# A change to a kernel

A Trainium2 kernel in raw Bass. Each change is traced through the code before it is run; then its result is given, and at the end why.

## The inputs

From the reference program:

~~~python
D_MODEL = 1024
BATCH = 1
SEQ = 128
DEPTH = 1
DEC_BATCH = 1
DEC_SEQ = 512
PAST_LEN = 128
GRID_W = 64
EPS = 1e-6
HY_CH = 512
HY_SHORT = 3
HY_EMB = 33
HY_FILT_HID = 64
HY_MIN_DECAY = math.log(1e-2) / 1.5
HY_MAX_DECAY = math.log(1e-2) / 0.3
GLA_HEADS = 4
GLA_DK = 64
GLA_DV = 128
GLA_KEY = GLA_HEADS * GLA_DK
GLA_VAL = GLA_HEADS * GLA_DV
GLA_RANK = 16
GLA_GATE_NORM = 16.0
GLA_CHUNK = 64
MIX_W = HY_CH + GLA_VAL
IN_COLS = 3 * HY_CH + 2 * GLA_KEY + 2 * GLA_VAL + 2 * GLA_RANK
PEER_HEADS = 8
PEER_NKEYS = 128
PEER_EXPERTS = PEER_NKEYS * PEER_NKEYS
PEER_DQ = 256
PEER_TOPK = 16
PEER_BLOCK = 128
kernel_name = "hyena_gla_peer_diffusion_step"
~~~

The reference program's inputs, by name, type and shape:

~~~text
x_prompt: float32 [1, 128, 1024]
x_sample: float32 [1, 512, 1024]
state_gla: float32 [1, 1, 2, 4, 64, 128]
c: float32 [1, 1024]
c_ctx: float32 [1024]
w_ada: float32 [1, 1024, 6144]
b_ada: float32 [1, 6144]
norm_pre1: float32 [1, 1024]
norm_post1: float32 [1, 1024]
norm_pre2: float32 [1, 1024]
norm_post2: float32 [1, 1024]
w_in: float32 [1, 1024, 3104]
hy_conv_w: float32 [1, 3, 1536]
hy_conv_b: float32 [1, 1536]
hf_w1: float32 [1, 33, 64]
hf_b1: float32 [1, 64]
hf_w2: float32 [1, 64, 64]
hf_b2: float32 [1, 64]
hf_w3: float32 [1, 64, 1024]
hf_freq: float32 [1, 64]
hy_bias: float32 [1, 512]
gla_w2_f: float32 [1, 16, 256]
gla_b_f: float32 [1, 256]
gla_w2_b: float32 [1, 16, 256]
gla_b_b: float32 [1, 256]
gla_norm: float32 [1, 128]
w_out: float32 [1, 1024, 1024]
peer_wq: float32 [1, 1024, 2048]
peer_keys: float32 [1, 8, 2, 128, 128]
peer_u: float32 [1, 16384, 1024]
peer_v: float32 [1, 16384, 1024]
~~~

## The kernel

This version passes the check below. Parts that the changes do not touch are left out, as marked.

~~~python
import math
from contextlib import ExitStack
import numpy as np
import concourse.bass as bass
from concourse import mybir
ALU = mybir.AluOpType
ACT = mybir.ActivationFunctionType
AX_X = mybir.AxisListType.X
F32 = mybir.dt.float32
F32R = mybir.dt.float32r
U32 = mybir.dt.uint32
U16 = mybir.dt.uint16
BF16 = mybir.dt.bfloat16
P = 128
D = 1024
KD = D // P
LP, LS = 128, 512
T = LP + LS
TH = T // 2
NT = T // P
HY = 512
CT = HY // P
SHORT = 3
ROW = 64
EMB, HID = 33, 64
DK, DV, HEADS = 64, 128, 4
RANK = 16
LRB = 32
LRM = LRB + RANK
GATE_NORM = 16.0
EPS = 1e-6
W_V, W_OG, W_QK, W_LR = 2048, 2560, 1536, 3072
PH, NKEYS, TOPK = 8, 128, 16
HP = 2 * PH
HK = PH * TOPK
NBLK = 128
KiB = 1024
NEG = -3.0e38
C_BADA = 0
# ... lines 40 to 43 left out
C_CW = C_POST2 + KD
C_CB = C_CW + SHORT * 3 * CT
C_HB = C_CB + 3 * CT
C_GB = C_HB + CT
C_ALL = C_GB + 4
NADA = 12
ADA_1, ADA_2 = 4, 10
TD = T - P
NTD = TD // P
TU = NT - 1
TA = TD - P
BLK_A = 52
NB_B = 16
QB = P // 4 // NB_B
TB = 4 * QB
BLK_C = BLK_A + NTD * NB_B
RING = 8
R2 = 4
GSLOT = 4
THALF = P // 2
NHALF = TD // THALF
POOL_FROM = 24
NDOT = 2 * HK
U_LAST = 44
DOTS_B = 2
DOTS_C = 1
GELU_U = U_LAST + 1
TURN_U = U_LAST + 2
TURN_BANK = (BLK_A + TURN_U + 2) % 4
def dots_before(n):
    m = n - BLK_A
    if m <= U_LAST:
        return -(-HK * m // (U_LAST + 1))
    if n <= BLK_C:
        return HK + DOTS_B * (m - U_LAST - 1)
    d = dots_before(BLK_C)
    if n <= NBLK:
        return d + DOTS_C * (n - BLK_C)
    return min(NDOT, d + DOTS_C * (NBLK - BLK_C) + 5 * (n - NBLK) // 3)
def dots_at(n):
    return range(dots_before(n), dots_before(n + 1))
GELU_P = next(n for n in range(NBLK) if dots_before(NBLK + n) == NDOT) + 1
V_FROM = GELU_P + 2
def values_before(n):
    return max(0, -(-HK * (n - V_FROM) // (NBLK - V_FROM)))
def values_at(n):
    return range(values_before(n), values_before(n + 1))
T_EARLY = 4
CAND = [(0, 2, 16), (2, 2, 8), (4, 4, 4), (8, 8, 2)]
NCAND = sum(na * nb for _, na, nb in CAND)
MIX_ORDER = [("mix", 0), ("mix", 1), ("mix", 2), ("turn", 0), ("mix", 3), ("turn", 1), ("mix", 4), ("turn", 2),
             ("turn", 3), ("ada", 10), ("turn", 4), ("ada", 11)]
KD_1 = 2
CG = 32
KV_ORDER = [(0, "f"), (0, "b"), (1, "f"), (4, "b"), (2, "f"), (3, "b"), (3, "f"), (2, "b")]
def seq_of(tile):
    return 0 if tile == 0 else 1
def bass_hybrid_layer(nc, x, cvec, w_ada, w_in, w_out, w_q, cols, hfcols, hf_w1, hf_w2, hf_w3,
                      gla_w2, gnorm, state, keys_t, u_t, u_rows, v_tab, zfeat, decay, tab_fwd, tab_inv, tab_p,
                      masks, ident_d, iota_d, out, out_state):
    a_dram = nc.dram_tensor("gelu_scratch", [P, NBLK, TA], F32, kind="Internal").ap()
    g_dram = nc.dram_tensor("gate_scratch", [NHALF, P, NBLK, THALF], F32, kind="Internal").ap()
    x_dram = nc.dram_tensor("residual_scratch", [T, D], F32, kind="Internal").ap()
    ctx = ExitStack()
    with ctx:
        base = 16 * KiB + 256
        def at(name, kib, shape, dt=F32):
            return nc.alloc_sbuf_tensor_at(name, shape, dt, offset=int(base + kib * KiB))
        def sem(name):
            return ctx.enter_context(nc.semaphore(name))
# ... lines 114 to 147 left out
        o_sb = at("o_sb", 148, [P, NT, 512])
        osq = at("osq", 146, [P, HEADS, DV])
        lr_sb = at("lr_sb", 178, [LRM, T])
        mix_sb = at("mix_sb", 148, [P, NT, D])
        diag = at("diag", 168, [P, 2, 512])
        sq_scr = at("sq_scr", 172, [P, D])
        h2T = at("h2T", 128, [P, KD, T])
        scores = at("scores", 148, [P, NT, HP, NKEYS])
        keysT = at("keysT", 188, [P, HP, NKEYS])
        qbuf = at("qbuf", 28, [P, 2, T])
        qwhi = at("qwhi", 128, [P, 2, KD, 128], F32R)
        qwlo = at("qwlo", 136, [P, 2, KD, 128], F32R)
        srep = at("srep", 201, [P, NKEYS])
        crep = at("crep", 128, [P, NCAND])
        cand = at("cand", 129, [P, PH, NCAND])
        oneh = at("oneh", 132, [P, HK, 16])
        cols_hk = at("cols_hk", 28, [P, 3, TD])
        uraw = at("uraw", 80, [P, 4, KD, 128])
        uhi = at("uhi", 96, [P, 2, KD, 128], F32R)
        ulo = at("ulo", 104, [P, 2, KD, 128], F32R)
        aout = at("aout", 112, [P, 4, TA])
        eA = at("eA", 122, [P, RING, 128])
        eB = at("eB", 126, [P, 2, TB, 128])
        gst = at("gst", 139, [P, 2, 128, 64])
        ugat = at("ugat", 0, [P, GSLOT, D])
        junk = at("junk", 134, [P, D])
        h2row = [at("h2row_u", 36, [P, D]), at("h2row_p", 16, [P, D])]
        h2turn = at("h2turn", 144, [P, D])
        idxs = at("idxs", 118, [P, 2, HK], U32)
        dots = at("dots", 119, [P, 2, HK])
        gate_s = at("gate_s", 120, [P, 2, HK])
        vraw = [at(f"vraw{b}", k, [P, D]) for b, k in enumerate((122, 126, 130, 28))]
        ain = [at(f"ain{b}", k, [P, R2, TA]) for b, k in enumerate((139, 96))]
# ... lines 181 to 184 left out
        vlo = at("vlo", 187, [P, R2, D], F32R)
        vgat = at("vgat", 40, [P, GSLOT, D])
        y0 = at("y0", 56, [P, D])
        x1b = at("x1b", 60, [P, NT, D])
        yout = at("yout", 80, [P, NT, D])
        place = [203 * KiB]
        def small(name, shape, dt=F32):
            n = int(np.prod(shape[1:])) * 4
            t = nc.alloc_sbuf_tensor_at(name, shape, dt, offset=base + place[0])
            place[0] += (n + 31) // 32 * 32
            return t
        ident = small("ident", [P, 128])
        iota = small("iota", [P, 128])
# ... lines 198 to 211 left out
        hbend = at("hbend", 201, [P, 4, NT])
        mask = at("mask", 201.25, [P, 2, 128])
        hfc = at("hfc", 202.25, [HID, 3])
        fw1 = at("fw1", 197, [EMB, HID])
        fw2 = at("fw2", 197.5, [HID, HID])
        modrow = at("modrow", 36, [P, 2, 512])
        zf = at("zf", 60, [EMB, T])
        ft = at("ft", 64, [HID, 2, T])
        gw2 = at("gw2", 183, [LRM, 256])
        gnrow = at("gnrow", 202.5, [P, 128])
        st_out = at("st_out", 196, [P, 2, 2, 128])
        sval = at("sval", 196, [P, NT, HP, 16])
        sidx = at("sidx", 33, [P, NT, HP, 16], U16)
        selw = at("selw", 188, [P, NT, 3, HK])
        work = at("work", 140, [P, 10, HK])
        itopf = at("itopf", 145, [P, HP, 16])
        ps = ctx.enter_context(nc.psum_tensor("ps", [P, 8, 512], F32))
        order = ["fa_p", "fa_s", "ada0", "fb_p", "fb_s", "ada1", "adc0", "ada2"]
        order += [f"fc{t}{d}" for t in range(NT) for d in "fb"]
        order += ["adc1", "ada3", "adc2", "adc3"]
        order += [f"kd{f}{d}" for f in range(KD_1) for d in "cs"]
        order += ["tr1_p0", "tr1_p1"] + [f"tr1_{k}" for k in range(KD)]
        order += [f"kd{f}{d}" for f in range(KD_1, NT) for d in "cs"]
        order += [f"hy{c}{s}" for c in range(3 * CT) for s in "ps"]
        order += [f"v{t}" for t in range(NT)]
        order += [f"zt{t}" for t in range(NT)]
        order += [f"zd{f}{d}" for f in range(NT) for d in "cs"]
        order += ["lrp", "lrs"]
        order += [f"yi{c}{s}" for c in range(CT) for s in "ps"]
        order += [f"qk{c}{s}" for c in range(4) for s in "ps"]
        order += [f"la{j}{s}" for j in range(4) for s in "ps"]
        order += ["ada4", "ada5", "og0", "og1", "adc4", "adc5", "ada6", "ada7", "og2", "og3", "og4", "adc6", "adc7"]
        order += [f"kT{c}" for c in range(NT)]
# ... lines 245 to 253 left out
        order += ["adc10", "adc11"] + [f"h{x}{h}" for x in "up" for h in range(2)]
        for h in range(HP):
            order += [f"q{h}p", f"q{h}s"]
            if h == 0:
                order += [f"gr1{s}{h_}" for s in range(2) for h_ in range(2)]
            else:
                order += [f"sc{h-1}p", f"sc{h-1}s"]
        order += [f"sc{HP-1}p", f"sc{HP-1}s"]
        unit = {u: n for n, u in enumerate(order)}
        assert len(unit) == len(order)
        bank_full = sem("bank_full")
        drained = [sem(f"drained{b}") for b in range(8)]
        def bank(u, a=0, b=512):
            return ps[:, unit[u] % 8, a:b]
        def wait_bank_free(eng, u):
            if unit[u] >= 8:
                eng.wait_ge(drained[unit[u] % 8], unit[u] // 8)
        def wait_unit(eng, u):
            eng.wait_ge(bank_full, unit[u] + 1)
        def drain_of(u):
            return drained[unit[u] % 8]
        def wait_drained(eng, u):
            eng.wait_ge(drained[unit[u] % 8], unit[u] // 8 + 1)
# ... lines 277 to 343 left out
        def last_unit(l):
            kind, i = l
            if kind == "ada":
                return f"ada{i}"
            if kind == "out":
                return f"mx{i // 512}{NT - 1}"
            if kind == "q":
                return f"q{i // P + 3}s"
            return {0: "hy3s", 512: "hy7s", 1024: "hy11s", W_V: f"v{NT - 1}", W_OG: f"og{NT - 1}", W_QK: "qk3s"}[i]
        def wtile(l):
            return wring[:, wslot[l] % 3]
        def wait_w(eng, l):
            eng.wait_ge(w_landed[wslot[l] % 3], 16 * (wslot[l] // 3 + 1))
        scols = slice(LP, T)
        def seq_cols(s):
            return (0, LP) if s == "p" else (LP, T)
# ... lines 360 to 375 left out
        ulo_ready = sem("ulo_ready")
# ... lines 377 to 381 left out
        cl_full = sem("cl_full")
        cl_drained = sem("cl_drained")
# ... lines 384 to 406 left out
        def loop(eng, n, body, *more):
            body(0, True, *more)
            with eng.Fori(1, n) as it:
                body(it, False, *more)
        def y_bank(t):
            return (2 + 2 * t) % 8
        block = ctx.enter_context(nc.Block())
        @block.sync
        def _(sp_):
            def small_load(dst, src, s):
                sp_.dma_start(dst, src).then_inc(s, 16)
# ... lines 418 to 425 left out
            def load_w(l):
                kind, i = l
                n = wslot[l]
                if n >= 3:
                    wait_unit(sp_, last_unit(loads[n - 3]))
                src, c0 = {"ada": (w_ada, 512 * i), "in": (w_in, i), "out": (w_out, i), "q": (w_q, i)}[kind]
                sp_.dma_start(wtile(l), src.rearrange("(k p) n -> p k n", p=P)[:, :, c0:c0 + 512]
                              ).then_inc(w_landed[n % 3], 16)
# ... lines 434 to 469 left out
            def load_u(n, slot):
                sp_.dma_start(uraw[:, slot], u_t[bass.ds(n, 1)].rearrange("o p k e -> p (o k) e")
                              ).then_inc(u_landed[slot], 16)
            def store_a(n, slot):
                sp_.wait_ge(gelu_done, n + 1)
                sp_.dma_start(a_dram[:, bass.ds(n, 1), :].rearrange("p o t -> p (o t)"), aout[:, slot]
                              ).then_inc(a_stored[slot], 16)
# ... lines 477 to 479 left out
            def step_a(it, first):
                for b in range(4):
                    n = it * 4 + b
                    store_a(n, b)
                    sp_.wait_ge(uhi_ready, n + 1)
                    sp_.wait_ge(ulo_ready, n + 1)
                    load_u(n + 4, b)
            loop(sp_, BLK_A // 4, step_a)
            HALF = NB_B // 2
            def store_g(c, half, part_):
                ii = slice(64 * part_, 64 * part_ + 64)
                sp_.dma_start(g_dram[bass.ds(c, 1)].rearrange("o p i t -> (o p) i t")[:, ii], gst[:, half, ii]
                              ).then_inc(g_stored[half], 16)
            def step_b(it, first):
                for b in range(NB_B):
                    n = it * NB_B + b + BLK_A
                    store_a(n, b % 4)
                    sp_.wait_ge(uhi_ready, n + 1)
                    sp_.wait_ge(ulo_ready, n + 1)
                    load_u(n + 4, b % 4)
                    if b == 0 and not first:
# ... lines 501 to 509 left out
            def load_2(n):
                b = n % R2
                if n >= R2:
                    sp_.wait_ge(vhi_ready, n - R2 + 1)
                    sp_.wait_ge(vlo_ready, n - R2 + 1)
                sp_.dma_start(vraw[b][:], v_tab[n * P:(n + 1) * P, :]).then_inc(v_landed[b], 16)
            def load_gates(m):
                if m >= 2:
                    sp_.wait_ge(w_ready, R2 * (m - 1))
                sp_.dma_start(ain[m % 2][:].rearrange("p i t -> p (i t)"),
                              a_dram[:, R2 * m:R2 * (m + 1), :].rearrange("p i t -> p (i t)")).then_inc(a_landed[m % 2], 16)
                if m >= 2:
                    sp_.wait_ge(wlo_ready, R2 * (m - 1))
                sp_.dma_start(gin[m % 2][:].rearrange("p c i t -> p c (i t)"),
                              g_dram[:, :, R2 * m:R2 * (m + 1), :].rearrange("c p i t -> p c (i t)")).then_inc(g_landed[m % 2], 16)
            for n in range(BLK_C, NBLK):
                store_a(n, n % 4)
                if n + 4 < NBLK:
                    sp_.wait_ge(uhi_ready, n + 1)
                    sp_.wait_ge(ulo_ready, n + 1)
                    load_u(n + 4, n % 4)
                if n == BLK_C + 2:
# ... lines 532 to 534 left out
                if n == BLK_C + 6:
                    for b in range(2):
                        sp_.wait_ge(g_stored[b], 32 * NTD)
                    for b in range(4):
                        sp_.wait_ge(a_stored[b], 16 * (BLK_C // 4))
# ... lines 540 to 554 left out
        def _(pe):
            def rows(t):
                return slice(t * P, (t + 1) * P)
            def transposes(u, pieces):
                wait_bank_free(pe, u)
                for j, a in enumerate(pieces):
                    last = pe.transpose(bank(u, j * P, (j + 1) * P), a, ident[:])
                last.then_inc(bank_full, 1)
            def both(up, us, m, pieces, wait=None):
                wait_bank_free(pe, up)
                wait_bank_free(pe, us)
                n = len(pieces)
                for j, (w, ap, as_) in enumerate(pieces):
                    p_ = pe.matmul(bank(up, 0, LP)[0:m], w, ap, start=(j == 0), stop=(j == n - 1))
                    s_ = pe.matmul(bank(us)[0:m], w, as_, start=(j == 0), stop=(j == n - 1))
                    if j == n - 1:
                        p_.then_inc(bank_full, 1)
                s_.then_inc(bank_full, 1)
            def ada(i):
                u = f"ada{i}"
                wait_w(pe, ("ada", i))
                wait_bank_free(pe, u)
                for k in range(KD):
                    g = k % 4
                    last = pe.matmul(bank(u)[CG * g:CG * (g + 1)], cs[:, k, :], wtile(("ada", i))[:, k, :],
                                     start=(k < 4), stop=(k >= KD - 4))
                last.then_inc(bank_full, 1)
            def ada_cols(i):
                u = f"adc{i}"
                pe.wait_ge(modrow_ready, i + 1)
                wait_bank_free(pe, u)
                for c in range(4):
                    last = pe.matmul(bank(u, 2 * c, 2 * c + 2), modrow[:, i % 2, c * P:(c + 1) * P], pick[:], start=True, stop=True)
                last.then_inc(bank_full, 1)
# ... lines 589 to 610 left out
            def spectrum(name, a_c, a_s, f0=0, f1=NT):
                for f in range(f0, f1):
                    for j, (d, a) in enumerate((("c", a_c), ("s", a_s))):
                        u = f"{name}{f}{d}"
                        wait_bank_free(pe, u)
                        if f == 0:
                            last = pe.matmul(bank(u), tabp[:, j], a(0), start=True, stop=True)
                        else:
                            for t in range(4):
                                last = pe.matmul(bank(u), tab[:, t, j, (f - 1) * P:f * P], a(1 + t),
                                                 start=(t == 0), stop=(t == 3))
                        last.then_inc(bank_full, 1)
# ... lines 623 to 640 left out
            def by_token(name, l, tiles=range(NT)):
                wait_w(pe, l)
                for t in tiles:
                    u = f"{name}{t}"
                    wait_bank_free(pe, u)
                    for k in range(KD):
                        last = pe.matmul(bank(u), hT[:, k, rows(t)], wtile(l)[:, k, :], start=(k == 0), stop=(k == KD - 1))
                    last.then_inc(bank_full, 1)
# ... lines 649 to 659 left out
            for c in range(CT):
# ... lines 661 to 663 left out
                pe.matmul(bank(up, 0, LP), Yc[:, 0, cc], tabp[:, 2], start=True, stop=False)
                pe.matmul(bank(up, 0, LP), Yn[:, 0, cc], tabp[:, 3], start=False, stop=True).then_inc(bank_full, 1)
                wait_bank_free(pe, us)
                for f in range(4):
# ... lines 668 to 737 left out
            def gate_rows(g):
                for n in range(4):
                    u = f"gr{g}{n // 2}{n % 2}"
                    pe.wait_ge(diag_ready, 4 * g + n + 1)
                    wait_bank_free(pe, u)
                    pe.matmul(bank(u), ones_m[:], diag[:, n % 2], start=True, stop=True).then_inc(bank_full, 1)
# ... lines 744 to 773 left out
            def key_scores(h):
                wait_drained(pe, f"q{h}p")
                wait_drained(pe, f"q{h}s")
                wait_bank_free(pe, f"sc{h}p")
                pe.matmul(bank(f"sc{h}p", 0, NKEYS), qbuf[:, h % 2, 0:LP], keysT[:, h, :], start=True, stop=True
                          ).then_inc(bank_full, 1)
                wait_bank_free(pe, f"sc{h}s")
                for t in range(1, NT):
                    last = pe.matmul(bank(f"sc{h}s", (t - 1) * NKEYS, t * NKEYS), qbuf[:, h % 2, rows(t)],
                                     keysT[:, h, :], start=True, stop=True)
                last.then_inc(bank_full, 1)
            def three_parts(ua, ub, whi_, wlo_):
                wait_bank_free(pe, ua)
                wait_bank_free(pe, ub)
                for k in range(KD):
                    for j, (w, h) in enumerate(((whi_, h2hi), (whi_, h2lo), (wlo_, h2hi))):
                        st, en = k == 0 and j == 0, k == KD - 1 and j == 2
                        first = pe.matmul(bank(ua, 0, TH), w[:, k, :], h[:, k, 0:TH], start=st, stop=en)
                        last = pe.matmul(bank(ub, 0, TH), w[:, k, :], h[:, k, TH:T], start=st, stop=en)
                first.then_inc(bank_full, 1)
                last.then_inc(bank_full, 1)
# ... lines 795 to 806 left out
            def first_products(n, b, first, beside=None):
                pe.wait_ge(uhi_ready, n + 1)
                pe.wait_ge(ulo_ready, n + 1)
                if not (first and b < 4):
                    pe.wait_ge(gelu_done, n - 3)
# ... lines 812 to 820 left out
            def step_a(it, first):
                for b in range(4):
                    first_products(it * 4 + b, b, first)
            def slots_to_rows(d):
                if d >= NTD:
                    return
                pe.wait_ge(sel_ready, d + 1)
                if d >= 2:
                    pe.wait_ge(cl_drained, d - 1)
                for j in range(3):
                    last = pe.transpose(ps[:, 6 + d % 2, j * P:(j + 1) * P], selw[:, 1 + d, j, :], ident[:])
                last.then_inc(cl_full, 1)
            loop(pe, BLK_A // 4 - 1, step_a)
            for n in range(BLK_A - 4, BLK_A):
                first_products(n, n % 4, False, slots_to_rows if n == BLK_A - 1 else None)
            def step_b(it, first, turn_after=None, take_before=None):
                for b in range(NB_B):
                    def gate_matrix(k):
                        q = 4 * QB * b + k
                        tok = it * P + q
                        quad = q // 4
                        if q % 4 == 0 and not (first and quad < 4):
                            pe.wait_ge(gate_staged, it * 32 + quad - 3)
                        pe.wait_ge(onehot_ready, tok + 1)
                        if k == 0:
                            pe.wait_ge(onehot_j_ready, it * NB_B + b + 1)
                        o_ = ps[:, 4 + quad % 4, (q % 4) * P:(q % 4 + 1) * P]
                        pe.matmul(o_, eB[:, b % 2, k], eA[:, q % RING], start=True, stop=True).then_inc(onehot_used, 1)
# ... lines 849 to 851 left out
                    if b == turn_after:
                        pe.wait_ge(w0_ready, 1)
                        pe.wait_ge(gelu_done, BLK_A + TURN_U - 1)
                        pe.transpose(ps[:, TURN_BANK, 0:P], dots[:, 0, :], ident[:]).then_inc(w_turned, 1)
            loop(pe, NTD - 2, step_b)
            step_b(NTD - 2, False, TURN_U % NB_B)
# ... lines 858 to 860 left out
            def second_ready(n):
                pe.wait_ge(vhi_ready, n + 1)
                pe.wait_ge(whi_ready, n + 1)
                pe.wait_ge(vlo_ready, n + 1)
                pe.wait_ge(wlo_ready, n + 1)
            def second_products(b, t, start, stop):
                for h in range(2):
                    for j, (w, v) in enumerate(((whi, vhi), (whi, vlo), (wlo, vhi))):
                        last = pe.matmul(ps[:, y_bank(t) + h, :], w[:, b, (t - 1) * P:t * P], v[:, b, h * 512:(h + 1) * 512],
                                         start=(start and j == 0), stop=(stop and j == 2))
                return last
            def step_2(it, first):
                for b in range(R2):
                    second_ready(it * R2 + b)
                    for t in range(1, NT):
                        if first and b == 0 and t == 1:
                            pe.wait_ge(gate_staged, TD // 4)
                        if first and b == 0 and t == 3:
                            pe.wait_ge(gelu_done, NBLK)
                        last = second_products(b, t, first and b == 0, False)
                    last.then_inc(s2_used, 1)
# ... lines 882 to 888 left out
        PI = 3.1415925
        MAGIC = 12582912.0
        @block.vector
        def _(dve):
            chain = [0]
            def seq(ins):
                chain[0] += 1
                ins.then_inc(seq_dve, 1)
                dve.wait_ge(seq_dve, chain[0])
            def rsqrt_mean(row, n, width, ms, rt, parts=1):
                v = stat[:, row, 0:n]
                if parts == 2:
                    seq(dve.tensor_tensor(v, v, stat[:, row, n:2 * n], ALU.add))
                dve.tensor_scalar(v, v, 1.0 / width, EPS, ALU.mult, ALU.add).then_inc(ms, 1)
                dve.wait_ge(rt, 1)
                seq(dve.reciprocal(v, v))
# ... lines 905 to 910 left out
            for layer, (name, b) in enumerate((("fa", 0), ("fb", 1))):
# ... lines 912 to 921 left out
                seq(dve.tensor_tensor(ft[:, 0], ft[:, 0], ft[:, 1], ALU.add))
                dve.tensor_scalar(ft[:, 0], ft[:, 0], PI, -PI, ALU.min, ALU.max).then_inc(f_arg, 1)
                dve.wait_ge(f_sin, layer + 1)
            def modulation(i):
                u = f"adc{i}"
                wait_unit(dve, u)
                seq_pair = bank(u, 0, 8).rearrange("p (c s) -> p c s", s=2)
                dve.tensor_tensor(mod[:, 4 * i:4 * i + 4, :], seq_pair,
                                  colv[:, C_BADA + 4 * i:C_BADA + 4 * i + 4].unsqueeze(2).broadcast_to([P, 4, 2]),
                                  ALU.add).then_inc(drain_of(u), 1)
                wait_drained(dve, u)
# ... lines 933 to 952 left out
            def modulated(dst, c, g):
                seq(dve.scalar_tensor_tensor(dst[:], mod[:, c:c + KD, :], 1.0,
                                             colv[:, g:g + KD].unsqueeze(2).broadcast_to([P, KD, 2]), ALU.add, ALU.mult))
# ... lines 956 to 1061 left out
            def er_of(r, j, c):
                return er[r, 2 * j:2 * j + 2, c].unsqueeze(2).broadcast_to([r.stop - r.start, 2, P])
            dve.wait_ge(spd_zero, 1)
            def before_chunk(j, c):
                for h in range(2):
                    r = slice(64 * h, 64 * h + 64)
                    last = dve.tensor_tensor(spd[r, j, c - 1, :, h], s_cur[r, j], er_of(r, j, c), ALU.mult)
                return last
# ... lines 1070 to 1121 left out
            def wait_gate_rows(g):
                for n in range(4):
                    wait_drained(dve, f"gr{g}{n // 2}{n % 2}")
# ... lines 1125 to 1137 left out
            def rsqrt_of(v, ms, rt, n):
                dve.tensor_scalar(v, v, 1.0 / D, EPS, ALU.mult, ALU.add).then_inc(ms, 1)
                dve.wait_ge(rt, n)
                seq(dve.reciprocal(v, v))
            def mixed(t):
                dve.wait_ge(mix_ssq, t + 1)
                v = stat[:, 2, t:t + 1]
                seq(dve.tensor_tensor(v, stat[:, 2, 8 + 2 * t:9 + 2 * t], stat[:, 2, 9 + 2 * t:10 + 2 * t], ALU.add))
                rsqrt_of(v, mix_ms, mix_rt, t + 1)
                seq(dve.scalar_tensor_tensor(mix_sb[:, t], mix_sb[:, t], v, g1row[:, seq_of(t)], ALU.mult, ALU.mult))
                dve.tensor_tensor(x_sb[:, t], x_sb[:, t], mix_sb[:, t], ALU.add).then_inc(x1_ready, 1)
                dve.wait_ge(x1_ssq, t + 1)
                v = stat[:, 3, t:t + 1]
                rsqrt_of(v, x1_ms, x1_rt, t + 1)
                dve.tensor_scalar(mix_sb[:, t], x_sb[:, t], v, None, ALU.mult).then_inc(xn2_ready, 1)
            def turned(t):
                s = seq_of(t)
                for h in range(2):
                    u = f"tr2_{t}{h}"
                    wait_unit(dve, u)
                    for j in range(4):
                        k = 4 * h + j
                        last = dve.tensor_scalar(h2T[:, k, t * P:(t + 1) * P], bank(u, j * P, (j + 1) * P), scale2[:, k, s:s + 1],
                                                 mod[:, 3 * KD + k, s:s + 1], ALU.mult, ALU.add)
                    last.then_inc(drain_of(u), 1)
# ... lines 1163 to 1168 left out
            def best_keys(t, h):
                s_ = scores[:, t, h]
                v_, i_ = sval[:, t, h], sidx[:, t, h]
                seq(dve.max(v_[:, 0:8], s_))
                seq(dve.match_replace(srep[:], v_[:, 0:8], s_, NEG))
                dve.max_index(i_[:, 0:8], v_[:, 0:8], s_)
                seq(dve.max(v_[:, 8:16], srep[:]))
                seq(dve.max_index(i_[:, 8:16], v_[:, 8:16], srep[:]))
            best = work[:, 0]
            pos = work[:, 1].bitcast(U32)
            def best_experts(t):
                val4 = sval[:, t].rearrange("p (h w) k -> p h w k", w=2)
                seq(dve.tensor_copy(itopf[:], sidx[:, t]))
                off = 0
                for a0, na, nb in CAND:
# ... lines 1184 to 1188 left out
                for h in range(PH):
                    c_ = cand[:, h]
                    b0, b1 = best[:, 16 * h:16 * h + 8], best[:, 16 * h + 8:16 * h + 16]
                    seq(dve.max(b0, c_))
                    seq(dve.match_replace(crep[:], b0, c_, NEG))
                    dve.max_index(pos[:, 16 * h:16 * h + 8], b0, c_)
                    seq(dve.max(b1, crep[:]))
                    seq(dve.max_index(pos[:, 16 * h + 8:16 * h + 16], b1, crep[:]))
                bv = best.rearrange("p (h k) -> p h k", k=TOPK)
                seq(dve.tensor_tensor(selw[:, t, 2].rearrange("p (h k) -> p h k", k=TOPK), bv,
                                      bv[:, :, 0:1].broadcast_to([P, PH, TOPK]), ALU.subtract))
                sh = [work[:, 2 + j].bitcast(U32) for j in range(4)]
# ... lines 1201 to 1203 left out
                seq(last)
                seq(dve.scalar_tensor_tensor(ra, sh[1], -2.0, sh[0], ALU.add, ALU.max))
                seq(dve.scalar_tensor_tensor(ra, sh[2], -8.0, ra, ALU.add, ALU.max))
                seq(dve.scalar_tensor_tensor(ra, sh[3], -24.0, ra, ALU.add, ALU.max))
                seq(dve.tensor_scalar(rb, ra, 8.0, 16.0, ALU.mult, ALU.add))
                seq(dve.scalar_tensor_tensor(rb, ra, 16.0, rb, ALU.mult, ALU.min))
                for m, c in ((4.0, 32.0), (2.0, 48.0)):
                    seq(dve.tensor_scalar(tmp, ra, m, c, ALU.mult, ALU.add))
                    seq(dve.tensor_tensor(rb, rb, tmp, ALU.min))
                seq(dve.tensor_tensor(rb, pos, rb, ALU.subtract))
                i4 = itopf[:].rearrange("p (h w) k -> p h w k", w=2)
                for j, rank in enumerate((ra, rb)):
                    seq(dve.tensor_tensor(oneh[:], rank.unsqueeze(2).broadcast_to([P, HK, 16]),
                                          iota[:, 0:16].unsqueeze(1).broadcast_to([P, HK, 16]), ALU.is_equal))
                    o4 = oneh[:].rearrange("p (h k) a -> p h k a", k=TOPK)
                    seq(dve.tensor_tensor(o4, o4, i4[:, :, j, :].unsqueeze(2).broadcast_to([P, PH, TOPK, 16]), ALU.mult))
                    seq(dve.tensor_reduce(selw[:, t, j], oneh[:], AX_X, ALU.add))
            dve.wait_ge(h2lo_ready, NT)
            dve.wait_ge(stored, 16)
            for h in range(HP):
                up, us = f"sc{h}p", f"sc{h}s"
                wait_unit(dve, up)
                dve.tensor_copy(scores[:, 0, h], bank(up, 0, NKEYS)).then_inc(drain_of(up), 1)
                wait_unit(dve, us)
                dve.tensor_copy(scores[:, 1:NT, h], bank(us).rearrange("p (t n) -> p t n", n=NKEYS)).then_inc(drain_of(us), 1)
                wait_drained(dve, up)
                wait_drained(dve, us)
                for t in range(T_EARLY):
                    best_keys(t, h)
            wait_gate_rows(1)
            for t in range(T_EARLY, NT):
                for h in range(HP):
                    best_keys(t, h)
            dve.wait_ge(h2row_ready, 1)
            for x, t in enumerate((TU, 0)):
                best_experts(t)
                seq(dve.scalar_tensor_tensor(work[:, 9], selw[:, t, 0], float(NKEYS), selw[:, t, 1], ALU.mult, ALU.add))
                dve.tensor_copy(idxs[:, x], work[:, 9]).then_inc(idx_ready, 1)
            for t in range(1, TU):
                best_experts(t)
            dve.sem_inc(topk_exp_in, 1)
            dve.wait_ge(topk_exp, 1)
            for t in range(NT):
                ev = selw[:, t, 2].rearrange("p (h k) -> p h k", k=TOPK)
                seq(dve.tensor_reduce(work[:, 2, 0:PH], ev, AX_X, ALU.add))
                seq(dve.reciprocal(work[:, 2, 0:PH], work[:, 2, 0:PH]))
                norm = work[:, 2, 0:PH].unsqueeze(2).broadcast_to([P, PH, TOPK])
                if t == 0:
                    seq(dve.tensor_tensor(gate_s[:, 1].rearrange("p (h k) -> p h k", k=TOPK), ev, norm, ALU.mult))
                elif t == TU:
                    dve.tensor_tensor(gate_s[:, 0].rearrange("p (h k) -> p h k", k=TOPK), ev, norm, ALU.mult).then_inc(sel_ready, 1)
                    dve.wait_ge(sel_ready, t)
                else:
                    dve.tensor_tensor(ev, ev, norm, ALU.mult).then_inc(sel_ready, 1)
                    dve.wait_ge(sel_ready, t)
            for d in range(NTD):
                dd = slice(d * P, (d + 1) * P)
                dve.wait_ge(cl_full, d + 1)
                c3 = cols_hk[:, 0:3, dd]
                dve.tensor_copy(c3, ps[:, 6 + d % 2, 0:3 * P].rearrange("p (j n) -> p j n", j=3)).then_inc(cl_drained, 1)
                dve.wait_ge(cl_drained, d + 1)
            dve.wait_ge(x1_stored, 16)
            dve.wait_ge(ulo_ready, BLK_A + 1)
            def split_u(n, b):
                dve.wait_ge(uhi_ready, n + 1)
                dve.wait_ge(h_full, n - 1)
                dve.tensor_tensor(ulo[:, b % 2], uraw[:, b % 4], uhi[:, b % 2].bitcast(F32), ALU.subtract).then_inc(ulo_ready, 1)
            def dot(g):
                x, k = g // HK, g % HK
                if g:
                    dve.wait_ge(dot_done, g)
                dve.wait_ge(u_gathered[g % GSLOT], 16 * (g // GSLOT + 1))
                dve.tensor_tensor_reduce(junk[:], ugat[:, g % GSLOT], h2row[x][:], 1.0, 0.0, ALU.mult, ALU.add,
                                         dots[:, x, k:k + 1]).then_inc(dot_done, 1)
            def slot_weights(x):
                dve.wait_ge(dots_gelu, x + 1)
                dve.tensor_tensor(dots[:, x], dots[:, x], gate_s[:, x], ALU.mult).then_inc(w0_ready, 1)
            for n in range(BLK_A, BLK_C):
                m = n - BLK_A
                if m == TURN_U + 1:
                    dve.wait_ge(w_turned, 1)
                    dve.tensor_copy(cols_hk[:, 2, TA:TD], ps[:, TURN_BANK, 0:P]).then_inc(w_taken, 1)
                    dve.wait_ge(w_taken, 1)
                for k in range(TB):
                    q = TB * m + k
                    if q >= RING:
                        dve.wait_ge(onehot_used, q + 1 - RING)
                    dve.tensor_scalar(eA[:, q % RING], iota[:], cols_hk[:, 0, q:q + 1], cols_hk[:, 2, q:q + 1],
                                      ALU.is_equal, ALU.mult).then_inc(onehot_ready, 1)
                    if k == 3:
                        split_u(n + 1, n + 1)
                    if k % 3 == 1:
                        for g in dots_at(n)[k // 3:k // 3 + 1]:
                            dot(g)
                if m == TURN_U:
                    slot_weights(0)
            for n in range(BLK_C, NBLK):
                if n + 1 < NBLK:
                    split_u(n + 1, n + 1)
                for g in dots_at(n):
                    dot(g)
            def weight(n):
                s, m = n % R2, n // R2
                if s == 0:
                    dve.wait_ge(a_landed[m % 2], 16 * (m // 2 + 1))
                    dve.wait_ge(g_landed[m % 2], 16 * (m // 2 + 1))
                g_ = gin[m % 2][:, 0:TA // THALF, s]
                dve.tensor_tensor(g_, g_, ain[m % 2][:, s].rearrange("p (c t) -> p c t", t=THALF), ALU.mult).then_inc(w_ready, 1)
            def low_parts(n):
                s = n % R2
                dve.wait_ge(vhi_ready, n + 1)
                dve.tensor_tensor(vlo[:, s], vraw[s][:], vhi[:, s].bitcast(F32), ALU.subtract).then_inc(vlo_ready, 1)
                dve.wait_ge(whi_ready, n + 1)
                dve.tensor_tensor(wlo[:, s].rearrange("p (c t) -> p c t", t=THALF), gin[n // R2 % 2][:, :, s],
                                  whi[:, s].bitcast(F32).rearrange("p (c t) -> p c t", t=THALF), ALU.subtract).then_inc(wlo_ready, 1)
            def add_value(g):
                s = g % GSLOT
                dve.wait_ge(v_gathered[s], 16 * (g // GSLOT + 1))
                if g == 0:
                    dve.wait_ge(w0_ready, 2)
                    dve.tensor_scalar(y0[:], vgat[:, s], dots[:, 1, 0:1], None, ALU.mult).then_inc(v_added, 1)
                else:
                    dve.wait_ge(v_added, g)
                    dve.scalar_tensor_tensor(y0[:], vgat[:, s], dots[:, 1, g:g + 1], y0[:], ALU.mult, ALU.add
                                             ).then_inc(v_added, 1)
# ... lines 1329 to 1339 left out
            def finish(n, t):
                dve.wait_ge(y_ssq, n + 1)
                v = stat[:, 0, t:t + 1]
                rsqrt_of(v, y_ms, y_rt, n + 1)
                y_ = y0[:] if t == 0 else ps[:, y_bank(t):y_bank(t) + 2, :].rearrange("p a e -> p (a e)")
                seq(dve.scalar_tensor_tensor(yout[:, t], y_, v, g2row[:, seq_of(t)], ALU.mult, ALU.mult))
                dve.tensor_tensor(yout[:, t], yout[:, t], x1b[:, t], ALU.add).then_inc(y_fin, 1)
# ... lines 1347 to 1350 left out
        def _(act):
            chain = [0]
            def seq(ins):
                chain[0] += 1
                ins.then_inc(seq_act, 1)
                act.wait_ge(seq_act, chain[0])
            def move(u, dst, src=None, func=ACT.Copy, **kw):
                wait_unit(act, u)
                act.activation(dst, bank(u) if src is None else src, func, **kw).then_inc(drain_of(u), 1)
            def mod_row(i):
                if i >= 2:
                    wait_unit(act, f"adc{i - 2}")
                move(f"ada{i}", modrow[:, i % 2])
                wait_drained(act, f"ada{i}")
                act.sem_inc(modrow_ready, 1)
# ... lines 1366 to 1438 left out
            def gate_rows(g):
                for n in range(4):
                    s, h = n // 2, n % 2
                    move(f"gr{g}{s}{h}", (g1row, g2row)[g][:, s, h * 512:(h + 1) * 512])
# ... lines 1443 to 1459 left out
            def turned(t):
                for h in range(2):
                    wait_drained(act, f"tr2_{t}{h}")
                act.activation(h2hi[:, :, t * P:(t + 1) * P], h2T[:, :, t * P:(t + 1) * P], ACT.Copy).then_inc(h2hi_ready, 1)
# ... lines 1464 to 1474 left out
            def split_q(h):
                l = ("q", 512 * (h // 4))
                if h % 4 == 0:
                    wait_w(act, l)
                if h >= 2:
                    wait_unit(act, f"q{h - 2}s")
                act.activation(qwhi[:, h % 2], wtile(l)[:, :, (h % 4) * P:(h % 4 + 1) * P], ACT.Copy).then_inc(qwhi_ready, 1)
# ... lines 1482 to 1495 left out
            act.activation(h2row[1][:], h2turn[:], ACT.Copy).then_inc(h2row_ready, 1)
            def split_u(n, b, first):
                act.wait_ge(u_landed[b % 4], n_round(n, b))
                if not (first and b < 2):
                    act.wait_ge(h_full, n - 1)
                    act.wait_ge(ulo_ready, n - 1)
                act.activation(uhi[:, b % 2], uraw[:, b % 4], ACT.Copy).then_inc(uhi_ready, 1)
            def n_round(n, b):
                return (n - b % 4) * 4 + 16
            def gelu(n, b, first):
                act.wait_ge(h_full, n + 1)
                if not first:
                    act.wait_ge(a_stored[b % 4], (n - b % 4) * 4)
                act.activation(aout[:, b % 4], ps[:, b % 4, 0:TA], ACT.Gelu_apprx_tanh).then_inc(gelu_done, 1)
            split_u(0, 0, True)
            def pair(n, b, first, first_split):
                split_u(n + 1, b + 1, first_split)
                gelu(n, b, first)
            def stage(it, b, first):
                for quad in range(QB * b, QB * b + QB):
                    act.wait_ge(onehot_used, it * P + 4 * (quad + 1))
                    half, off = quad // 16, (quad % 16) * 4
                    if quad % 16 == 0 and not first:
                        act.wait_ge(g_stored[half], it * 32)
                    act.activation(gst[:, half, :, off:off + 4], ps[:, 4 + quad % 4, :].rearrange("p (q i) -> p i q", q=4),
                                   ACT.Copy).then_inc(gate_staged, 1)
            def slot_keys(m):
                act.wait_ge(cl_drained, m // NB_B + 1)
                if m >= 2:
                    act.wait_ge(onehot_used, TB * (m - 1))
                for k in range(TB):
                    q = TB * m + k
                    last = act.activation(eB[:, m % 2, k], iota[:], ACT.Abs, bias=cols_hk[:, 1, q:q + 1], scale=-1.0)
                seq(last)
                act.activation(eB[:, m % 2], eB[:, m % 2], ACT.Relu, bias=1.0, scale=-1.0).then_inc(onehot_j_ready, 1)
            def slot_gelu(x):
                act.wait_ge(dot_done, HK * (x + 1))
                act.activation(dots[:, x], dots[:, x], ACT.Gelu_apprx_tanh).then_inc(dots_gelu, 1)
            for b in range(4):
                pair(b, b, True, b == 0)
            with act.Fori(1, BLK_A // 4 - 1) as it:
                for b in range(4):
                    pair(it * 4 + b, b, False, False)
            for n in range(BLK_A - 4, BLK_A):
                if n == BLK_A - 2:
                    act.wait_ge(topk_exp_in, 1)
                    act.activation(selw[:, :, 2], selw[:, :, 2], ACT.Exp).then_inc(topk_exp, 1)
                if n == BLK_A - 1:
                    slot_keys(0)
                pair(n, n % 4, False, False)
            def step_b(it, first):
                for b in range(NB_B):
                    n = it * NB_B + b + BLK_A
                    split_u(n + 1, b + 1, False)
                    if n == BLK_A + GELU_U:
                        slot_gelu(0)
                    if n + 1 < BLK_C:
                        slot_keys(n + 1 - BLK_A)
                    stage(it, b, first)
                    gelu(n, b, False)
            for it in range(NTD):
                step_b(it, it == 0)
            def high_v(n):
                s = n % R2
                if n >= R2:
                    act.wait_ge(s2_used, n - R2 + 1)
                act.wait_ge(v_landed[s], 16 * (n // R2 + 1))
                act.activation(vhi[:, s], vraw[s][:], ACT.Copy).then_inc(vhi_ready, 1)
            def high_w(n):
                act.wait_ge(w_ready, n + 1)
                act.activation(whi[:, n % R2].rearrange("p (c t) -> p c t", t=THALF), gin[n // R2 % 2][:, :, n % R2], ACT.Copy
                               ).then_inc(whi_ready, 1)
            for n in range(BLK_C, NBLK):
                if n + 1 < NBLK:
                    split_u(n + 1, (n + 1) % 4, False)
                if n == NBLK - 1:
                    for b in range(R2):
                        high_v(b)
                gelu(n, n % 4, False)
            for n in range(NBLK):
                if n >= R2:
# ... lines 1577 to 1580 left out
            for t in range(NT):
                if t == 0:
                    act.wait_ge(v_added, HK)
                else:
                    act.wait_ge(y_tile, t)
# ... lines 1586 to 1590 left out
        def _(pool):
            pool.memset(w_lr[:], 0.0).then_inc(w_lr_clear, 1)
            wait_unit(pool, f"yi{CT - 1}s")
            pool.memset(spd[:], 0.0).then_inc(spd_zero, 1)
            pool.wait_ge(ld_lr, 16 * 5)
            for t in range(NT):
                wait_drained(pool, f"og{t}")
                o_ = og_sb[:, t].rearrange("p (h e) -> p h e", e=DV)
                pool.tensor_tensor(o_, o_, gnrow[:].unsqueeze(1).broadcast_to([P, HEADS, DV]), ALU.mult).then_inc(gate_ready, 1)
            for t in range(NT):
                tt = slice(t * P, (t + 1) * P)
                pool.wait_ge(h2hi_ready, t + 1)
                pool.tensor_tensor(h2lo[:, :, tt], h2T[:, :, tt], h2hi[:, :, tt].bitcast(F32), ALU.subtract).then_inc(h2lo_ready, 1)
            for h in range(HP):
                l = ("q", 512 * (h // 4))
                pool.wait_ge(qwhi_ready, h + 1)
                if h % 4 == 0:
                    wait_w(pool, l)
                pool.tensor_tensor(qwlo[:, h % 2], wtile(l)[:, :, (h % 4) * P:(h % 4 + 1) * P], qwhi[:, h % 2].bitcast(F32),
                                   ALU.subtract).then_inc(qwlo_ready, 1)
            def split_u(n, b, first):
                pool.wait_ge(uhi_ready, n + 1)
                if not (first and b < 2):
                    pool.wait_ge(h_full, n - 1)
                pool.tensor_tensor(ulo[:, b % 2], uraw[:, b % 4], uhi[:, b % 2].bitcast(F32), ALU.subtract).then_inc(ulo_ready, 1)
            def step_u(it, first):
                for b in range(4):
                    split_u(it * 4 + b, b, first)
            def gather_u(g):
                if g >= GSLOT:
                    pool.wait_ge(dot_done, g - GSLOT + 1)
                pool.indirect_dma_start(out=ugat[:, g % GSLOT], out_offset=None, in_=u_rows,
                                        in_offset=bass.IndirectOffsetOnAxis(ap=idxs[:, g // HK, g % HK:g % HK + 1], axis=0)
                                        ).then_inc(u_gathered[g % GSLOT], 16)
            def gather_v(k):
                if k >= GSLOT:
                    pool.wait_ge(v_added, k - GSLOT + 1)
                pool.indirect_dma_start(out=vgat[:, k % GSLOT], out_offset=None, in_=v_tab,
                                        in_offset=bass.IndirectOffsetOnAxis(ap=idxs[:, 1, k:k + 1], axis=0)
                                        ).then_inc(v_gathered[k % GSLOT], 16)
            step_u(0, True)
            with pool.Fori(1, POOL_FROM // 4) as it:
                step_u(it, False)
            pool.wait_ge(x1_stored, 16)
            pool.wait_ge(idx_ready, 1)
            for b in range(GSLOT):
                split_u(POOL_FROM + b, b, False)
                gather_u(b)
            with pool.Fori(POOL_FROM // 4 + 1, BLK_A // 4) as it:
                step_u(it, False)
            split_u(BLK_A, 0, False)
            pool.wait_ge(idx_ready, 2)
            for g in range(GSLOT, NDOT):
                gather_u(g)
            pool.wait_ge(h_full, NBLK)
            for k in range(GSLOT):
                gather_v(k)
            for k in range(GSLOT, HK):
                gather_v(k)
def shape_constants():
    f32 = np.float32
    dec, feat = [], []
    deltas = np.abs(np.linspace(math.log(1e-2) / 1.5, math.log(1e-2) / 0.3, HY, dtype=f32))
    for L in (LP, LS):
        t = np.linspace(0.0, 1.0, L, dtype=f32)[:, None]
        dec.append(np.exp(-t * deltas[None, :]).astype(f32))
# ... lines 1657 to 1662 left out
    def tables(L):
        ang = np.pi * np.outer(np.arange(L), 2 * np.arange(L) + 1) / (2 * L)
        return np.cos(ang), np.sin(ang)
    C, S = tables(LS)
    fwd = np.stack([C, S], 1).reshape(4, P, 2, LS).transpose(1, 0, 2, 3)
    inv = np.stack([C.T / LS, S.T / LS], 1).reshape(4, P, 2, LS).transpose(1, 0, 2, 3)
    C, S = tables(LP)
# ... lines 1670 to 1672 left out
    c = {"zfeat": np.concatenate(feat, 1), "decay": decay, "tab_fwd": fwd, "tab_inv": inv, "tab_p": tabp,
         "masks": masks, "ident": np.eye(P), "iota": np.broadcast_to(np.arange(P), (P, P))}
    return {k: np.ascontiguousarray(v, dtype=f32) for k, v in c.items()}
def kernel(**inputs):
    import concourse.bacc as _bacc
    from concourse.bass_utils import run_bass_kernel_spmd as _run
    a = {k: np.asarray(v) for k, v in inputs.items()}
    def columns(v):
        return v.reshape(-1, P).T
    cols = [columns(a["b_ada"][0]), columns(a["norm_pre1"][0]), columns(a["norm_pre2"][0]),
            columns(a["norm_post1"][0]), columns(a["norm_post2"][0]),
# ... lines 1684 to 1702 left out
    for name, v in data.items():
        arrays[f"in_{name}"] = np.ascontiguousarray(v)
        args.append(nc.dram_tensor(f"in_{name}", v.shape, F32, kind="ExternalInput").ap())
    outs = [("out_x", [T, D]), ("out_state", [1, 1, 2, HEADS, DK, DV])]
    for name, shape in outs:
        args.append(nc.dram_tensor(name, shape, F32, kind="ExternalOutput").ap())
# ... lines 1709 to 1712 left out
def build(nc, args):
    args[-1] = args[-1].rearrange("b l q h d e -> (b l) q h d e")
    bass_hybrid_layer(nc, *args)
~~~

## The check

Each version is built for the chip and then run in the instruction-level simulator with its race detector on. The run must end, and the outputs must be finite and agree with the reference within bounds. A version can fail by a data race, a semaphore race, a deadlock, NaN or inf, wrong values, a read of memory that it has not written, or a refusal by the build. The simulator fills memory that was never written with NaN and refuses most reads of bytes that still belong to an earlier tile.

## Change 1, to the kernel above

~~~diff
--- before.py
+++ after.py
@@ -65,6 +65,8 @@
 POOL_FROM = 24
 NDOT = 2 * HK
 U_LAST = 44
+N_EARLY = 6
+DOTS_E = 2
 DOTS_B = 2
 DOTS_C = 1
 GELU_U = U_LAST + 1
@@ -72,8 +74,10 @@
 TURN_BANK = (BLK_A + TURN_U + 2) % 4
 def dots_before(n):
     m = n - BLK_A
+    if m <= 0:
+        return DOTS_E * max(0, m + N_EARLY)
     if m <= U_LAST:
-        return -(-HK * m // (U_LAST + 1))
+        return DOTS_E * N_EARLY - (-(HK - DOTS_E * N_EARLY) * m // (U_LAST + 1))
     if n <= BLK_C:
         return HK + DOTS_B * (m - U_LAST - 1)
     d = dots_before(BLK_C)
@@ -160,7 +164,7 @@
         srep = at("srep", 201, [P, NKEYS])
         crep = at("crep", 128, [P, NCAND])
         cand = at("cand", 129, [P, PH, NCAND])
-        oneh = at("oneh", 132, [P, HK, 16])
+        oneh = at("oneh", 132, [P, HK, 16], BF16)
         cols_hk = at("cols_hk", 28, [P, 3, TD])
         uraw = at("uraw", 80, [P, 4, KD, 128])
         uhi = at("uhi", 96, [P, 2, KD, 128], F32R)
@@ -224,7 +228,7 @@
         sidx = at("sidx", 33, [P, NT, HP, 16], U16)
         selw = at("selw", 188, [P, NT, 3, HK])
         work = at("work", 140, [P, 10, HK])
-        itopf = at("itopf", 145, [P, HP, 16])
+        itopf = at("itopf", 145, [P, HP, 16], BF16)
         ps = ctx.enter_context(nc.psum_tensor("ps", [P, 8, 512], F32))
         order = ["fa_p", "fa_s", "ada0", "fb_p", "fb_s", "ada1", "adc0", "ada2"]
         order += [f"fc{t}{d}" for t in range(NT) for d in "fb"]
@@ -1217,7 +1221,9 @@
                                           iota[:, 0:16].unsqueeze(1).broadcast_to([P, HK, 16]), ALU.is_equal))
                     o4 = oneh[:].rearrange("p (h k) a -> p h k a", k=TOPK)
                     seq(dve.tensor_tensor(o4, o4, i4[:, :, j, :].unsqueeze(2).broadcast_to([P, PH, TOPK, 16]), ALU.mult))
-                    seq(dve.tensor_reduce(selw[:, t, j], oneh[:], AX_X, ALU.add))
+                    for w in (8, 4, 2):
+                        seq(dve.tensor_tensor(oneh[:, :, 0:w], oneh[:, :, 0:w], oneh[:, :, w:2 * w], ALU.add))
+                    seq(dve.tensor_tensor(selw[:, t, j], oneh[:, :, 0], oneh[:, :, 1], ALU.add))
             dve.wait_ge(h2lo_ready, NT)
             dve.wait_ge(stored, 16)
             for h in range(HP):
@@ -1263,7 +1269,7 @@
                 dve.tensor_copy(c3, ps[:, 6 + d % 2, 0:3 * P].rearrange("p (j n) -> p j n", j=3)).then_inc(cl_drained, 1)
                 dve.wait_ge(cl_drained, d + 1)
             dve.wait_ge(x1_stored, 16)
-            dve.wait_ge(ulo_ready, BLK_A + 1)
+            dve.wait_ge(ulo_ready, BLK_A - N_EARLY + 1)
             def split_u(n, b):
                 dve.wait_ge(uhi_ready, n + 1)
                 dve.wait_ge(h_full, n - 1)
@@ -1278,6 +1284,10 @@
             def slot_weights(x):
                 dve.wait_ge(dots_gelu, x + 1)
                 dve.tensor_tensor(dots[:, x], dots[:, x], gate_s[:, x], ALU.mult).then_inc(w0_ready, 1)
+            for n in range(BLK_A - N_EARLY, BLK_A):
+                split_u(n + 1, n + 1)
+                for g in dots_at(n):
+                    dot(g)
             for n in range(BLK_A, BLK_C):
                 m = n - BLK_A
                 if m == TURN_U + 1:
@@ -1636,9 +1646,8 @@
             for b in range(GSLOT):
                 split_u(POOL_FROM + b, b, False)
                 gather_u(b)
-            with pool.Fori(POOL_FROM // 4 + 1, BLK_A // 4) as it:
-                step_u(it, False)
-            split_u(BLK_A, 0, False)
+            for n in range(POOL_FROM + GSLOT, BLK_A - N_EARLY + 1):
+                split_u(n, n, False)
             pool.wait_ge(idx_ready, 2)
             for g in range(GSLOT, NDOT):
                 gather_u(g)
~~~

### Trace

1. The diff, in order:
   - Constants `N_EARLY = 6` and `DOTS_E = 2` are added. `dots_before` gets an `m <= 0` branch and a new slope for `m <= U_LAST`.
   - `oneh` and `itopf` (SBUF, kib 132 and 145) become BF16.
   - The `tensor_reduce` in `best_experts` becomes three in-place adds on `oneh` plus one final add into `selw[:, t, j]`.
   - The DVE wait on `ulo_ready` changes from `BLK_A + 1` = 53 to `BLK_A - N_EARLY + 1` = 47.
   - A new DVE loop covers n = 46..51 and calls `split_u(n + 1, n + 1)` and `dot(g)`. It touches `ulo`, `uraw`, `uhi`, `junk`, `ugat`, `h2row[0]` and `dots`, and raises `ulo_ready` and `dot_done`.
   - Pool's `Fori` and its `split_u(BLK_A, 0, False)` are replaced by static `split_u(n, n, False)` for n = 28..46.

2. Dot schedule. `dots_before(46)` = 2·0 = 0, (47) = 2, (51) = 10, and (52) with m = 0 gives 12. At m = 1 it is 12 + ceil(116/45) = 15, at m = 44 it is 12 + ceil(5104/45) = 126, and at m = 45 the next branch gives 128. The count is continuous and at most 3 per block. TB = 4·QB = 8, so `k % 3 == 1` fires at k = 1, 4, 7 and takes indices 0, 1, 2, which is room for three. No dot is lost. `GELU_P` uses only n ≥ 128 and is unaffected.

3. BF16 operands. `itopf` holds key indices 0..127, exact in bfloat16's 8 significant bits. `oneh` holds 0 or 1, then 0 or an index. Each row of 16 has one match, so the adds 8, 4, 2 and the last add keep one nonzero value exact. Does the in-place add overlap harmfully? Each writes exactly its first input's range, `[0:w]`, and reads `[w:2w]`, which is disjoint; `seq` puts a semaphore wait between the instructions. The operands are in SBUF on VectorE, where bf16 at 2-byte alignment is legal. Both buffers shrink, so no overlap is added.

4. Is the handover of `ulo_ready` itself ordered? Pool supplies blocks 0..3, then 4..23, then 24..27, then 28..46: 47 increments. DVE waits for 47 before its first split, of block 47, so the two incrementers do not interleave. DVE then makes splits 47..52 in the new loop and 53 onward in the existing loop. Slot indices agree: Pool's `n % 2`, `n % 4` match ACT's `b % 2`, `b % 4`. Each block has exactly one owner.

5. Early dots and gathers. `gather_u(0..3)` is issued before Pool's splits 28..46; later gathers wait `idx_ready` 2 and `dot_done`. Dot 4 needs gather 4, which needs `dot_done` ≥ 1, met by dot 0. `idx_ready` is raised by DVE before the top-k exponent handshake. These lines form no cycle.

6. What must DVE pass before the new loop? In program order it runs `dve.sem_inc(topk_exp_in, 1)`, `dve.wait_ge(topk_exp, 1)`, the gate normalisation, the loop with `dve.wait_ge(cl_full, d + 1)`, the `x1_stored` wait, the `ulo_ready` wait for 47, and only then the split of block 47. Who raises `topk_exp`? The printed ACT lines do: in `for n in range(BLK_A - 4, BLK_A)`, `if n == BLK_A - 2:` waits `topk_exp_in` and issues the Exp with `.then_inc(topk_exp, 1)`. So ACT must reach n = 50 first.

7. Can ACT reach n = 50? It must first issue `pair(47)`, `pair(48)` and `pair(49)`.
   - `pair(47)`, the last trip of `act.Fori(1, 12)`: `split_u(48)` waits `h_full` ≥ 47 and `ulo_ready` ≥ 47. Pool reaches 47, and PE can do block 46 with `ulo_ready` ≥ 47, so this passes.
   - `gelu(47)` waits `h_full` ≥ 48, meaning block 47's product. PE's `first_products(47)` begins with `pe.wait_ge(ulo_ready, 48)`.
   - `pair(48)` calls `split_u(49)`, which waits `act.wait_ge(ulo_ready, n - 1)` = 48 directly.

   The 48th increment belongs to DVE's split of block 47. The increment lines of `h_full` in `first_products` are left out, but the printed ACT wait for `ulo_ready` 48 already stops ACT at or before `split_u(49)`, without relying on them.

8. Does anything else supply `ulo_ready` 48? Pool's new loop ends at 46 and Pool goes on to gathers only, where the old code went on to split through block 52. The DVE copy of `split_u` is the only other printed incrementer, and it sits behind `topk_exp`. In the old code Pool carried blocks 47..52 while DVE was still in its top-k work, so ACT could reach n = 50; the shortened range removes that supplier.

9. A second cycle has the same root. DVE's `cl_full` wait needs PE's `slots_to_rows`, first passed as `beside` at n = BLK_A - 1 = 51. PE's `first_products(51)` and those of 47..50 before it need `ulo_ready` from 48 upward. Even without `topk_exp`, DVE would wait for `cl_full` 1 while PE waits at block 47 for `ulo_ready` 48.

10. Could a race or wrong value come first? `ugat`, `dots` and `junk` are touched by the new loop only after the blocked wait, so no early dot runs. The BF16 change is exact and ordered by `seq`. Pool's static splits carry the same waits as before. Nothing earlier shows a fault.

11. Weighing. DVE waits for ACT's Exp at block 50, ACT waits for `ulo_ready` 48 at the latest in `split_u(49)`, and only DVE can raise it. Engines run their streams in order, so this holds on every schedule; a stop without progress is the forecast.

Verdict before the run: it deadlocks (chance of passing: 3 in 100).

### Result

The version deadlocked.

~~~text
DeadlockException: Deadlock detected!
simulate(): machine quiescent with 17 timeline(s) still parked — deadlock:
  core 0 I-13567: parked on SemWait { wait: SyncWait { sync_type: semaphore, id: 202, ant_name: Some("h_full"), wait_mode: sem_ge_reg, wait_value: None, wait_reg: Some("Activation_tmp_13556") }, receive_overhead_ns: 4 }
  core 0 I-16006: parked on SemWait { wait: SyncWait { sync_type: semaphore, id: 183, ant_name: Some("dot_done"), wait_mode: sem_ge_imm, wait_value: Some(1), wait_reg: None }, receive_overhead_ns: 8 }
  core 0 I-17544: parked on SemWait { wait: SyncWait { sync_type: semaphore, id: 203, ant_name: Some("gelu_done"), wait_mode: sem_ge_reg, wait_value: None, wait_reg: Some("SP_tmp_283") }, receive_overhead_ns: 0 }
  core 0 I-3744: parked on SemWait { wait: SyncWait { sync_type: semaphore, id: 201, ant_name: Some("ulo_ready"), wait_mode: sem_ge_reg, wait_value: None, wait_reg: Some("PE_tmp_3740") }, receive_overhead_ns: 12 }
  core 0 I-9761: parked on SemWait { wait: SyncWait { sync_type: semaphore, id: 205, ant_name: Some("topk_exp"), wait_mode: sem_ge_imm, wait_value: Some(1), wait_reg: None }, receive_overhead_ns: 7 }
[cut]
~~~

## Trying a fix

Steps 6 to 9 found it: `topk_exp` 1 parks VectorE; PE's register-valued `ulo_ready` wait, ACT's `h_full`, SP's `gelu_done` and Pool's `dot_done` 1 follow. Splits 47..51 must precede `topk_exp` and `cl_full`; split 52 must follow `cl_drained`, awaited by `slot_keys(0)`. The message is cut.

~~~diff
--- before.py
+++ after.py
@@ -1249,4 +1249,21 @@
                 best_experts(t)
             dve.sem_inc(topk_exp_in, 1)
+            dve.wait_ge(x1_stored, 16)
+            dve.wait_ge(ulo_ready, BLK_A - N_EARLY + 1)
+            def split_u(n, b):
+                dve.wait_ge(uhi_ready, n + 1)
+                dve.wait_ge(h_full, n - 1)
+                dve.tensor_tensor(ulo[:, b % 2], uraw[:, b % 4], uhi[:, b % 2].bitcast(F32), ALU.subtract).then_inc(ulo_ready, 1)
+            def dot(g):
+                x, k = g // HK, g % HK
+                if g:
+                    dve.wait_ge(dot_done, g)
+                dve.wait_ge(u_gathered[g % GSLOT], 16 * (g // GSLOT + 1))
+                dve.tensor_tensor_reduce(junk[:], ugat[:, g % GSLOT], h2row[x][:], 1.0, 0.0, ALU.mult, ALU.add,
+                                         dots[:, x, k:k + 1]).then_inc(dot_done, 1)
+            for n in range(BLK_A - N_EARLY, BLK_A - 1):
+                split_u(n + 1, n + 1)
+                for g in dots_at(n):
+                    dot(g)
             dve.wait_ge(topk_exp, 1)
             for t in range(NT):
@@ -1269,21 +1286,8 @@
                 dve.tensor_copy(c3, ps[:, 6 + d % 2, 0:3 * P].rearrange("p (j n) -> p j n", j=3)).then_inc(cl_drained, 1)
                 dve.wait_ge(cl_drained, d + 1)
-            dve.wait_ge(x1_stored, 16)
-            dve.wait_ge(ulo_ready, BLK_A - N_EARLY + 1)
-            def split_u(n, b):
-                dve.wait_ge(uhi_ready, n + 1)
-                dve.wait_ge(h_full, n - 1)
-                dve.tensor_tensor(ulo[:, b % 2], uraw[:, b % 4], uhi[:, b % 2].bitcast(F32), ALU.subtract).then_inc(ulo_ready, 1)
-            def dot(g):
-                x, k = g // HK, g % HK
-                if g:
-                    dve.wait_ge(dot_done, g)
-                dve.wait_ge(u_gathered[g % GSLOT], 16 * (g // GSLOT + 1))
-                dve.tensor_tensor_reduce(junk[:], ugat[:, g % GSLOT], h2row[x][:], 1.0, 0.0, ALU.mult, ALU.add,
-                                         dots[:, x, k:k + 1]).then_inc(dot_done, 1)
             def slot_weights(x):
                 dve.wait_ge(dots_gelu, x + 1)
                 dve.tensor_tensor(dots[:, x], dots[:, x], gate_s[:, x], ALU.mult).then_inc(w0_ready, 1)
-            for n in range(BLK_A - N_EARLY, BLK_A):
+            for n in range(BLK_A - 1, BLK_A):
                 split_u(n + 1, n + 1)
                 for g in dots_at(n):
~~~

Splits 47..51 raise `ulo_ready` to 52 before VectorE waits for `topk_exp`, so ACT passes block 50 and PE enters block 51, where `slots_to_rows` likely supplies all four `cl_full` counts. Split 52 follows `cl_drained`, which frees `slot_keys(0)`. Dots 0..9 now precede gate normalisation; `junk` overlaps `oneh`, whose last use is already waited for. Left-out lines and a race hidden by the deadlock remain the risk; passing is likely. Chance of passing: 85 in 100.

The patched version passed the check.

The pass confirms the new order of splits, dots and top-k handshakes in the simulator; the patched version was not run on a chip. It cures the fault and keeps all six early blocks, but gate normalisation now stands behind dots 0..9. "Splits 47..51 must precede `topk_exp`" is too strong: ACT's Exp needs splits 47..49, while 50 and 51 are needed before `cl_full`. That `slots_to_rows` supplies four counts rests on left-out lines.

## Why change 1 failed

The rule, from the code, is that a wait must not precede in one stream the increment that its signaller needs. Before the change Pool split through block 52, so ACT reached its Exp and PE its `slots_to_rows` with no split from VectorE.

A chip would hang too: engines synchronise only through semaphores, and the Trainium skill's hang-debugging page names an unsatisfiable set of semaphore waits as a cause (not run).

The trace in hindsight. Steps 6 to 8 decided it. Recounting the 47 Pool increments, the waits of `split_u(49)` and `gelu(47)`, and the dot counts 12, 15, 126 and 128 agrees.

Step 7 left out-of-view `h_full` increments aside and bounded ACT at or before `split_u(49)`. The message puts ACT on `h_full`, which fits `gelu(47)`, one call earlier. `first_products(47)` does not begin with the `ulo_ready` wait, as step 7 has it: the wait for `uhi_ready` 48 comes first, and ACT's `split_u(47)` meets it. Step 8 goes too far with block 52: in the old code Pool's split of it needed `uhi_ready` 53, which ACT raises only after `slot_keys(0)` and so after VectorE's first `cl_drained`, when the top-k work is over. Neither point changes the forecast. The second cycle of step 9 is real by the code, though VectorE never reached it in the failing run. The patched version avoids it, since `ulo_ready` reaches 52 before VectorE waits for `cl_full`. Its pass settles the bfloat16 one-hot and early-dot doubts only for the simulator.

To carry over. When work that raises a semaphore moves to another engine's stream, list every wait that precedes it there and check that each signaller can get that far on the increments that other streams still make and those that stand before the wait in the new stream.
